# A change to a kernel

A Trainium2 kernel in Tile. Each change is traced through the code before it is run; then its result is given, and at the end why.

## The inputs

From the reference program:

~~~python
D_MODEL = 1024
BATCH = 1
SEQ = 1024
DEPTH = 2
DEC_BATCH = 1
DEC_SEQ = 64
PAST_LEN = 128
CHUNK = 64
N_EVEN = (DEPTH + 1) // 2
N_ODD = DEPTH // 2
A_WIDTH = D_MODEL // 2
A_HEAD_DIM = 64
A_HEADS = A_WIDTH // A_HEAD_DIM
A_DECAY_LORA = 64
A_ICL_LORA = 64
A_GATE_LORA = 128
A_PROJ = 3 * A_WIDTH + A_DECAY_LORA + A_ICL_LORA + A_GATE_LORA
A_NORM_EPS = 64e-5
B_VWIDTH = D_MODEL // 2
B_KWIDTH = B_VWIDTH // 2
B_HEADS = 4
B_KEY_DIM = B_KWIDTH // B_HEADS
B_VAL_DIM = B_VWIDTH // B_HEADS
B_GATE_LORA = 16
B_GATE_NORM = 16.0
B_PROJ = 2 * B_KWIDTH + 2 * B_VWIDTH + B_GATE_LORA
MIX_PROJ = A_PROJ + B_PROJ
C_HEAD_DIM = 64
C_HEADS = D_MODEL // C_HEAD_DIM
C_PAST_CHUNKS = 8
C_PAST_ROWS = C_PAST_CHUNKS * CHUNK
C_BAND = C_PAST_ROWS + CHUNK
C_REL_CLIP = 128
FFN_HIDDEN = ((8 * D_MODEL + 3 * 256 - 1) // (3 * 256)) * 256
LN_EPS = 1e-5
DEEPNORM_ALPHA = (2.0 * DEPTH) ** 0.25
DEEPNORM_BETA = (8.0 * DEPTH) ** -0.25
NEG_INF = -1e30
F32 = jnp.float32
~~~

The reference program's inputs, by name, type and shape:

~~~text
x_prompt: float32 [1, 1024, 1024]
x_sample: float32 [1, 64, 1024]
state_a_wkv: float32 [1, 1, 8, 64, 64]
state_a_shift: float32 [1, 1, 1792]
state_b_gla: float32 [1, 1, 4, 64, 128]
cache_c_k: float32 [1, 1, 16, 128, 64]
cache_c_v: float32 [1, 1, 16, 128, 64]
w_in_mix: float32 [1, 1024, 3344]
a_mu: float32 [1, 1792]
a_w0: float32 [1, 512]
a_w2: float32 [1, 64, 512]
a_a0: float32 [1, 512]
a_a2: float32 [1, 64, 512]
a_g2: float32 [1, 128, 512]
a_k_k: float32 [1, 512]
a_k_a: float32 [1, 512]
a_r_k: float32 [1, 8, 64]
a_ln_w: float32 [1, 512]
a_ln_b: float32 [1, 512]
b_alpha_up: float32 [1, 16, 256]
b_alpha_bias: float32 [1, 256]
b_norm_w: float32 [1, 128]
w_out_mix: float32 [1, 1024, 1024]
c_w_qkv: float32 [1, 1024, 3072]
c_rel_bias: float32 [1, 16, 257]
c_w_o: float32 [1, 1024, 1024]
ln1_w: float32 [2, 1024]
ln1_b: float32 [2, 1024]
ln2_w: float32 [2, 1024]
ln2_b: float32 [2, 1024]
ffn_w_in: float32 [2, 1024, 5632]
ffn_w_out: float32 [2, 2816, 1024]
~~~

## The kernel

This version passes the check below. Parts that the changes do not touch are left out, as marked.

~~~python
from contextlib import ExitStack
from types import SimpleNamespace
import numpy as np
import concourse.bass as bass
import concourse.tile as tile
from concourse import mybir
F32 = mybir.dt.float32
F32R = mybir.dt.float32r
U8 = mybir.dt.uint8
AF = mybir.ActivationFunctionType
ALU = mybir.AluOpType
PS = bass.MemoryType.PSUM
DR = bass.MemoryType.DRAM
D = 1024
# ... lines 15 to 68 left out
class Kern:
# ... lines 70 to 76 left out
    def load_w(self, src, shape):
        nc = self.nc
        raw = self.wp.tile(shape, F32, tag="wr", name="wr", bufs=2)
        self.last_w = nc.sync.dma_start(raw, src).ins
        hi = self.wp.tile(shape, F32R, tag="wh", name="wh", bufs=self.WB)
        lo = self.wp.tile(shape, F32R, tag="wl", name="wl", bufs=self.WB)
# ... lines 83 to 104 left out
    def gemm_ts(self, ps, ws, hi, lo, kts, cols):
        n = len(kts)
        for i, kt in enumerate(kts):
# ... lines 108 to 110 left out
            self.T.matmul(ps, xh, wl, start=False, stop=(lo is None and i == n - 1))
            if lo is not None:
# ... lines 113 to 122 left out
    def setup(self):
        nc, tc, ctx = self.nc, self.tc, self.ctx
        self.WB = 4
# ... lines 126 to 130 left out
        self.wp = ctx.enter_context(tc.tile_pool(name="wp", bufs=2))
# ... lines 132 to 148 left out
        self.NSL, self.slot = 4, 0
# ... lines 150 to 170 left out
    def load_xt(self, hf, src=None, kts=range(8), cols=None, pool=None):
        x, cs = self.xt[hf], cols or slice(0, self.N[hf])
        n = cs.stop - cs.start
        for kt in kts:
            raw = pool.tile([128, n], F32, tag="yr", name="yraw", bufs=8) if pool else self.wp.tile([128, n], F32, tag="wr", name="xraw", bufs=2)
            self.nc.sync.dma_start(raw, self.a[f"xt{hf}"][:, kt, cs] if src is None else src[kt, :, cs])
# ... lines 177 to 242 left out
    def inproj_rwkv(self, hf, pool, w0={}):
        nc, V, A, G, T = self.nc, self.V, self.A, self.G, self.T
        n, c0 = self.N[hf], self.base[hf]
        for ct in (4, 5, 6, 7, 12, 13, 0, 8, 1, 9, 2, 10, 3, 11):
# ... lines 247 to 250 left out
            if ct < 12:
                which, p = ct // 4, ct % 4
                nc.sync.dma_start(self.rkv_d[which, p, :, c0 : c0 + n], xs)
                if which == 1:
# ... lines 255 to 267 left out
            elif ct == 12:
# ... lines 269 to 453 left out
    def rw2(self, sp, u):
# ... lines 455 to 472 left out
        t0 = sp.tile([128, n, 128], F32, tag="t0", name="t0", bufs=1)
# ... lines 474 to 479 left out
        nc.sync.dma_start(t0, self.mats(self.t_d[sl], n))
        u.btt = sp.tile([128, n, 2, 64], F32, tag="btt", name="btt", bufs=3)
        ttt = u.btt[:, :, 0, :]
        for h in range(2):
            A.copy(ttt[QH[h]], t0[QH[h], :, QH[h]])
# ... lines 485 to 491 left out
        for l in range(2):
# ... lines 493 to 496 left out
            if l == 0:
                A.copy(ys, pY)
                for c in range(n):
                    T.matmul(pZ[:, c, :], t0[:, c, :], ys[:, c, :], start=True, stop=True)
# ... lines 501 to 506 left out
    def state(self, sp, p, src=None):
        s = sp.tile([64, 2, 64], F32, tag=f"S{p}", name="S", bufs=2)
        if src is None:
# ... lines 510 to 516 left out
        def st(tag, w, bufs=2, rows=128):
# ... lines 518 to 538 left out
        bs, mv, rstd = st("bs", 12)[:W], st("mv", 4)[:W], st("rstd", 2)[:W]
        u.on = on = st("on", 128)[:W]
# ... lines 541 to 556 left out
        py = self.sbank("py")
# ... lines 558 to 563 left out
    def rwkv(self, hf, sp, n, src, S):
# ... lines 565 to 574 left out
        def three(i):
# ... lines 576 to 580 left out
            elif hf == 0 and c0 == PA - 64 * n:
# ... lines 582 to 651 left out
            G.tensor_tensor(rstd, rstd, self.mhalf, op=ALU.pow)
            A.mul(on, on, rstd)
            ps = self.sbank("gpy")
            T.transpose(ps[:, 256:384], on, self.ident)
            y = sp.tile([128, 2, 64], F32, tag="gy", name="gy", bufs=2)
            V.scalar_tensor_tensor(y, ps[:, 256:384].rearrange("p (h s) -> p h s", h=2), self.gnwh, sg[:, :, cs],
                                   op0=ALU.mult, op1=ALU.mult)
            nc.sync.dma_start(self.yg_d[4 + 2 * p : 6 + 2 * p, :, y0 + 64 * c : y0 + 64 * c + 64].rearrange("k p t -> p k t"), y)
        return S
    def gla(self, hf, sp, n, S):
        nc = self.nc
        def tile(p):
            return sp.tile([128, 128], F32, tag=f"gS{p}", name="gS", bufs=2)
        if S is None:
            S = [None, None]
            for p in range(2):
                s = tile(p)
                nc.sync.dma_start(s, self.a["gla0"][p])
                s = self.gla_unit(sp, p, 1, self.base[0] + SMP, s, SMP)
                nc.sync.dma_start(self.a["s_gla"][p], s)
                S[p] = tile(p)
                self.G.memset(S[p], 0.0)
                yield
        for c in range(0, (PA, NB)[hf] // 64, n):
            for p in range(2):
                S[p] = self.gla_unit(sp, p, n, self.base[hf] + 64 * c, S[p], 64 * c)
                yield
        if hf == 0:
            for p in range(2):
                nc.sync.dma_start(self.gla_d[p], S[p])
    def toks(self, hf):
        n = self.N[hf]
        t = [(i, 128 * i, min(128, n - 128 * i)) for i in range((n + 127) // 128)]
        return [t[i] for i in (2, 0, 3, 1, 4)] if self.paired and hf else t
    def load_acc(self, hf, src, pool):
        acc = {}
        for i, t0, m in self.toks(hf):
            acc[i] = pool.tile([128, D], F32, tag="acc", name="acc", bufs=len(self.toks(hf)))
            self.nc.sync.dma_start(acc[i][:m], src[self.base[hf] + t0 : self.base[hf] + t0 + m, :])
        return acc
    def tsg(self, hf, acc, wsrc, pairs, hi, lo, first, after=None, packed=None, between=None):
        def load(nh):
            ws = []
            for pr in pairs:
                h_, l_ = self.load_w(wsrc(nh, pr), [128, 2, 512])
                ws += [(h_[:, j, :], l_[:, j, :]) for j in range(2)]
            return ws
        kts = [2 * pr + j for pr in pairs for j in range(2)]
        def part(ws, nh, i, t0, m):
            two = packed and m == 64
            ps = self.bank()
            if two:
                self.gemm_ts(ps, ws, packed, None, kts, lambda x: x[:, 0:128])
            else:
                self.gemm_ts(ps[:m], ws, hi, lo, kts, lambda x: x[:, t0 : t0 + m])
            a = acc[i][:m, 512 * nh : 512 * nh + 512]
            if first:
                self.V.scalar_tensor_tensor(a, a, ALPHA, ps[:m], op0=ALU.mult, op1=ALU.add)
            else:
                self.V.tensor_tensor(a, a, ps[:m], op=ALU.add)
            if two:
                self.V.tensor_tensor(a, a, ps[m:], op=ALU.add)
        if after is None or between:
            for nh in range(2):
                ws = load(nh)
                for i, t0, m in self.toks(hf):
# ... lines 718 to 724 stand in the diff
            for i, t0, m in self.toks(hf):
                for nh in range(2):
                    part(ws[nh], nh, i, t0, m)
                after(i)
    def pack(self, pool):
        xt = self.xt[0]
        xs = pool.tile([128, 8, 128], F32R, tag="xpk", name="xpk", bufs=1)
        self.A.copy(xs[:, :, 0:64], xt.hi[:, :, SMP:])
        self.G.tensor_copy(xs[:, :, 64:128], xt.lo[:, :, SMP:])
        return lambda kt: xs[:, kt, :]
    def proj(self, hf, acc, wname, after, pool=None, between=None):
        xt = self.xt[hf]
# ... lines 737 to 743 stand in the diff
            self.nc.sync.dma_start(gb[:, j, :], bass.AP(tensor=src.tensor, offset=src.offset + layer * D, ap=[[0, 128], [1, D]]))
        V, A, G, T = self.V, self.A, self.G, self.T
        xt = self.xt[hf]
        def tile(i):
            t0 = 128 * i
            m = min(128, self.N[hf] - t0)
            a = acc[i][:m]
            halves = []
            bs = self.ap.tile([128, 2, 6], F32, tag="bs", name="bs", bufs=2)[:m]
            for j in range(2):
                V.bn_stats(bs[:, j, :], a[:, 512 * j : 512 * j + 512])
            mv = self.ap.tile([128, 2], F32, tag="mv", name="mv", bufs=2)[:m]
            V.bn_aggr(mv, bs)
            rstd = self.ap.tile([128, 1], F32, tag="rstd", name="rstd", bufs=2)[:m]
            G.tensor_scalar(rstd, mv[:, 1:2], 1.0, 1e-5, op0=ALU.mult, op1=ALU.add)
            G.tensor_tensor(rstd, rstd, self.mhalf[:m], op=ALU.pow)
            for j in range(2):
                c = slice(512 * j, 512 * j + 512)
                V.scalar_tensor_tensor(a[:, c], a[:, c], mv[:, 0:1], gb[:m, 0, c], op0=ALU.subtract, op1=ALU.mult)
                if j == 0:
                    A.mul(a[:, c], a[:, c], rstd)
                    G.tensor_tensor(a[:, c], a[:, c], gb[:m, 1, c], op=ALU.add)
                else:
                    V.scalar_tensor_tensor(a[:, c], a[:, c], rstd, gb[:m, 1, c], op0=ALU.mult, op1=ALU.add)
                if transpose:
                    ps = self.tpsum()
                    for k in range(4):
                        kt = 4 * j + k
                        T.transpose(ps[:, m * k : m * k + m], a[:, 128 * kt : 128 * kt + 128], self.ident[:m, :m])
                    p3 = ps[:, : 4 * m].rearrange("p (k t) -> p k t", k=4)
                    ks, ts = slice(4 * j, 4 * j + 4), slice(t0, t0 + m)
                    if sums is None:
                        self.split(xt.hi[:, ks, ts], xt.lo[:, ks, ts], p3)
                    else:
# ... lines 778 to 784 stand in the diff
    def ffn(self, hf, layer, acc, hp, after, last=None):
        n, xt, V, A = self.N[hf], self.xt[hf], self.V, self.A
        hs = {}
        done = 0
        for j in range(NHT):
            wg = self.load_w(self.a["w_fi"][layer, j], [128, 8, 128])
            wu = self.load_w(self.a["w_fi"][layer, NHT + j], [128, 8, 128])
            sg = self.banks(hf)
            self.gemm_ws(wg, xt, sg)
            t = hp.tile([128, n], F32, tag="ht", name="ht", bufs=2)
            for ps, c0, w in sg:
                A.activation(t[:, c0 : c0 + w], ps, AF.Tanh, scale=0.5)
                V.scalar_tensor_tensor(t[:, c0 : c0 + w], t[:, c0 : c0 + w], 1.0, ps, op0=ALU.add, op1=ALU.mult)
            su = self.banks(hf)
            self.gemm_ws(wu, xt, su)
            for ps, c0, w in su:
                V.scalar_tensor_tensor(t[:, c0 : c0 + w], t[:, c0 : c0 + w], 0.5, ps, op0=ALU.mult, op1=ALU.mult)
            hh = hp.tile([128, SMP + 128 if hf == 0 else n], F32R, tag="hh", name="hh", bufs=self.HB)
            hl = hp.tile([128, SMP if hf == 0 else n], F32R, tag="hl", name="hl", bufs=self.HB)
            A.copy(hh[:, :n], t)
            m = hl.shape[1]
            V.tensor_tensor(hl, t[:, :m], hh[:, :m].bitcast(F32), op=ALU.subtract)
            if hf == 0:
                V.tensor_tensor(hh[:, n : n + 64], t[:, m:n], hh[:, m:n].bitcast(F32), op=ALU.subtract)
            hs[j] = (hh, hl)
            end = j + 1
            if end in self.GROUPS:
                self.tsg(hf, acc, lambda nh, pr: self.a["w_fo"][layer, nh, pr], range(done // 2, end // 2),
                         lambda kt: hs[kt][0], lambda kt: hs[kt][1], done == 0, after() if end == NHT else None,
                         (lambda kt: hs[kt][0][:, SMP : SMP + 128]) if hf == 0 else None, last)
                for i in range(done, end):
                    del hs[i]
                done = end
            yield j
    def s_operands(self, pool, tmp):
        V, A = self.V, self.A
        hi, lo = self.xt[1].hi, self.xt[1].lo
        H = slice(0, 320), slice(320, 640)
        K = slice(0, 4), slice(4, 8)
        x = {"A11": [(t[:, K[0], H[0]]) for t in (hi, lo)], "A12": [(t[:, K[1], H[0]]) for t in (hi, lo)],
             "A22": [(t[:, K[1], H[1]]) for t in (hi, lo)], "S1": [(t[:, K[0], H[1]]) for t in (hi, lo)]}
        for n in ("S2", "S3", "S4"):
            x[n] = [pool.tile([128, 4, 320], F32R, name=n + p, tag=n + p) for p in "hl"]
        held = set()
        def put(n, cs, src, eng=None):
            self.split(x[n][0][:, :, cs], x[n][1][:, :, cs], src, eng)
        def chunk(q, p):
            cs = slice(64 * (q % 5), 64 * (q % 5) + 64)
            own, other = (("A11", "A12"), ("S1", "A22"))[:: 1 if q < 5 else -1]
            here = (q + 5) % 10 in held
            for n, src in zip(own, p):
                if n != "S1" or not here:
                    put(n, cs, src)
            if not here:
                held.add(q)
                return
            def tmp_(n):
                return tmp.tile([128, 4, 64], F32, tag=n, name=n, bufs=1)
            def back(n, t):
                V.tensor_tensor(t, x[n][0][:, :, cs].bitcast(F32), x[n][1][:, :, cs].bitcast(F32), op=ALU.add)
                return t
            c, s, t = tmp_("sc"), tmp_("ss"), tmp_("st")
            u, v = tmp_("su"), s
            if q < 5:
                a11, a12 = p
                back("S1", c)
                V.tensor_tensor(s, c, back("A22", t), op=ALU.add)
            else:
                a11, a12 = back("A11", t), None
                A.copy(c, p[0])
                V.tensor_tensor(s, p[1], c, op=ALU.add)
            put("S1", cs, s, self.G)
            V.tensor_tensor(c, a11, c, op=ALU.subtract)
            put("S3", cs, c, self.G)
            V.tensor_tensor(u, s, a11, op=ALU.subtract)
            put("S2", cs, u, self.G)
            V.tensor_tensor(v, a12 or back("A12", t), u, op=ALU.subtract)
            put("S4", cs, v, self.G)
        def sums(i, p1, p2):
            for e in range(2):
                chunk(2 * i + e, [p[:, :, 64 * e : 64 * e + 64] for p in (p1, p2)])
        return x, sums
    def s_weights(self, j, layer, turn):
        V, A, G, nc = self.V, self.A, self.G, self.nc
# ... lines 869 to 875 stand in the diff
            hi, lo = turn("wh", F32R)[:, :m], turn("wl", F32R)[:, :m]
            A.copy(hi, src)
            V.tensor_tensor(lo, src, hi.bitcast(F32), op=ALU.subtract)
            for i, n in enumerate(names):
                B[n] = hi[:, 4 * i : 4 * i + 4], lo[:, 4 * i : 4 * i + 4]
        put(("B11", "B21"), g)
        G.tensor_tensor(g[:, b1], u[:, b1], g[:, b1], op=ALU.subtract)
        G.tensor_tensor(u[:, b1], u[:, b2], u[:, b1], op=ALU.subtract)
        put(("B22",), u[:, b2])
        G.tensor_tensor(u[:, b2], u[:, b2], g[:, b1], op=ALU.subtract)
        put(("T3", "T2"), u)
# ... lines 887 to 897 stand in the diff
                for kt in range(4):
                    T.matmul(ps, wh[:, kt, :], xh[:, kt, :], start=(first and kt == 0), stop=False, skip_group_check=True)
                    T.matmul(ps, wh[:, kt, :], xl[:, kt, :], start=False, stop=False, skip_group_check=True)
                    T.matmul(ps, wl[:, kt, :], xh[:, kt, :], start=False, stop=(kt == 3), skip_group_check=True)
            def tmp(n, w=320):
                return hp.tile([128, w], F32, tag=n, name=n, bufs=2)
            t = tmp("ht", 640)
            t1, t2 = t[:, :320], t[:, 320:]
            c1, c2, c3 = tmp("c1"), tmp("c2"), tmp("c3")
            product(pa, "A11", "B11", True)
            A.copy(c1, pa)
            product(pc, "S1", "T1", True)
            product(pb, "S2", "T2", True)
            V.tensor_tensor(c1, pb, c1, op=ALU.add)
            V.tensor_tensor(c2, pc, c1, op=ALU.add)
            product(pd, "S3", "T3", True)
            V.tensor_tensor(c3, pd, c2, op=ALU.add)
            product(pe, "S4", "B22", True)
            V.tensor_tensor(c2, pe, c2, op=ALU.add)
            product(pa, "A12", "B21", False)
            A.activation(t1, pa, AF.Tanh, scale=0.5)
            V.scalar_tensor_tensor(t1, t1, 1.0, pa, op0=ALU.add, op1=ALU.mult)
            G.tensor_tensor(t1, t1, c2, op=ALU.mult)
            product(pd, "A22", "T4", False)
            V.tensor_tensor(c1, pd, c1, op=ALU.add)
            A.activation(t2, c1, AF.Tanh, scale=0.5)
            V.scalar_tensor_tensor(t2, t2, 1.0, c1, op0=ALU.add, op1=ALU.mult)
            G.tensor_tensor(t2, t2, c3, op=ALU.mult)
            hh, hl = hidden(j)
            A.activation(hh, t, AF.Copy, scale=0.5)
            V.scalar_tensor_tensor(hl, t, 0.5, hh.bitcast(F32), op0=ALU.mult, op1=ALU.subtract)
            hs[j] = hh, hl
            end = j + 1
            if end in self.GROUPS:
                self.tsg(1, acc, lambda nh, pr: self.a["w_fo"][layer, nh, pr], range(done // 2, end // 2),
                         lambda kt: hs[kt][0], lambda kt: hs[kt][1], done == 0, after() if end == NHT else None)
                for i in range(done, end):
                    del hs[i]
                done = end
    def bias_setup(self, pool):
        nc = self.nc
        r = pool.tile([128, NA], F32, tag="ht", name="r", bufs=2)[0:16, 0:384]
        nc.sync.dma_start(r[:, 127:384], self.a["rel_flip"])
        self.V.tensor_copy(r[:, 0:127], r[:, 127:128].to_broadcast([16, 127]))
        nc.sync.dma_start(self.brow_d, r)
    def bias_copies(self, h):
        self.nc.sync.dma_start(self.bias_d[h], self.brow_d[h : h + 1, :].to_broadcast([128, 384]))
    def cache_setup(self, pool):
        nc, T = self.nc, self.T
        for q in range(4):
            cv = pool.tile([128, 4, 64], F32, tag="ck", name="cv", bufs=1)
            nc.sync.dma_start(cv, self.a["ck_v"][4 * q : 4 * q + 4].rearrange("h t d -> t h d"))
            hl = pool.tile([128, 4, 2, 64], F32R, tag="ckh", name="cvh", bufs=1)
            self.split(hl[:, :, 0, :], hl[:, :, 1, :], cv)
            nc.sync.dma_start(self.vd[1024:1152, 512 * q : 512 * q + 512], hl.rearrange("t h l d -> t (h l d)").bitcast(F32))
        for q in range(2):
            ck = pool.tile([128, 8, 64], F32, tag="ck", name="ck", bufs=1)
            nc.sync.dma_start(ck, self.a["ck_k"][8 * q : 8 * q + 8].rearrange("h t d -> t h d"))
            ps = self.tpsum()
            for k in range(4):
                T.transpose(ps[:, 128 * k : 128 * k + 128], ck[:, 2 * k : 2 * k + 2, :].rearrange("t h d -> t (h d)"), self.ident)
            hi = pool.tile([128, 512], F32R, tag="ckh", name="ckh", bufs=1)
            lo = pool.tile([128, 512], F32R, tag="ckl", name="ckl", bufs=1)
            self.split(hi, lo, ps)
            for l, t in ((0, hi), (1, lo)):
                nc.sync.dma_start(self.kd[l, 512 * q : 512 * q + 512, 1024:1152].rearrange("(k p) t -> p k t", p=128),
                                  t.bitcast(F32).rearrange("p (k t) -> p k t", k=4))
    def kcols(self, hf):
        return [(0, PA, 0), (SMP, 64, 1152)] if hf == 0 else [(0, NB, PA)]
    def qk(self, hf, hp, pool, bufs):
        nc, V, A, T, n, xt = self.nc, self.V, self.A, self.T, self.N[hf], self.xt[hf]
        c0 = self.base[hf]
        for ct in (hp, 8 + hp):
# ... lines 971 to 993 left out
            if hf == 0:
# ... lines 995 to 997 left out
                nc.sync.dma_start(self.a["s_k"][2 * hp : 2 * hp + 2].rearrange("h t d -> t h d"),
                                  kt.rearrange("t (h d) -> t h d", h=2))
            else:
# ... lines 1001 to 1004 left out
                for h in range(2):
                    nc.sync.dma_start(self.a["p_k"][2 * hp + h].rearrange("(j t) d -> t j d", j=4), kt[:, :, h, :])
    def vproj(self, hf, pool, bufs):
        nc, A, V, xt = self.nc, self.A, self.V, self.xt[hf]
        packed = self.pack(pool) if hf == 0 else None
        for nh in range(2):
# ... lines 1011 to 1014 left out
            for i, t0, m in self.toks(hf):
# ... lines 1016 to 1021 left out
                else:
                    self.gemm_ts(ps, ws, xt.h, xt.l, list(range(8)), lambda x: x[:, t0 : t0 + m])
                    f = None
                if hf == 1:
                    r0 = PA + t0
                    dst = self.a["p_v"][8 * nh : 8 * nh + 8, r0 - 512 : r0 - 512 + m, :] if r0 >= 512 else None
                elif t0 == SMP:
                    r0 = 1152
                    dst = self.a["s_v"][8 * nh : 8 * nh + 8]
                else:
                    r0, dst = t0, None
                hl = pool.tile([128, 8, 2, 64], F32R, tag="vh", name="vh", bufs=bufs)
                self.split(hl[:m, :, 0, :], hl[:m, :, 1, :], (ps if f is None else f)[:m].rearrange("t (h d) -> t h d", h=8))
                nc.sync.dma_start(self.vd[r0 : r0 + m, 1024 * nh : 1024 * nh + 1024], hl[:m].rearrange("t h l d -> t (h l d)").bitcast(F32))
                if dst is not None:
                    if f is None:
# ... lines 1038 to 1040 left out
    def attention(self, hf, hp, sp, parts=None):
# ... lines 1042 to 1049 left out
        vs = slice(256 * hp, 256 * hp + 256)
# ... lines 1051 to 1057 left out
        tiles = []
        for q in range((PA, NB)[hf] // 128):
            qt = q + kt0 * hf
            tiles.append((128 * q, 128, [(k, 128 * k, 128) for k in range(max(0, qt - 4), qt + 1)]))
        groups = [tiles[:3], tiles[3:]] if hf else [tiles, [(SMP, 64, [(kt0, PA, 128), (kt0 + 1, PA + 128, 64)])]]
        for h in range(2):
            rows = slice(128 * hp + 64 * h, 128 * hp + 64 * h + 64)
# ... lines 1065 to 1075 left out
            bd = self.bias_d[2 * hp + h]
# ... lines 1077 to 1081 left out
            for grp in groups:
                ng, first = len(grp), grp[0][2][0][0]
                if parts is None:
                    ph, pl = (sp.tile([128, 9, 128], F32R, tag=t, name=t, bufs=self.PB) for t in ("ph", "pl"))
                else:
                    ph, pl = parts[self.turn % len(parts)]
                    self.turn += 1
                for i, (q0, m, keys) in enumerate(grp):
                    nk = sum(kk for _, _, kk in keys)
                    k0 = keys[0][1]
                    b0 = bw - nk if m == 128 else bw - 256
                    qc = slice(q0, q0 + m)
                    np_ = 2 if nk > 512 else 1
                    w = nk // np_
                    sps = self.at_ps.tile([128, 2, 512], F32, tag="s", name="sps", bufs=1)
                    for pz in range(np_):
                        kc = slice(k0 + w * pz, k0 + w * pz + w)
                        T.matmul(sps[:m, pz, :w], qs[:, 0, qc], ks[:, kc], start=True, stop=False)
                        T.matmul(sps[:m, pz, :w], qs[:, 1, qc], ks[:, kc], start=False, stop=True)
                    s = sp.tile([128, bw], F32, tag="s", name="s", bufs=self.QB)
                    mx = sp.tile([128, 4], F32, tag="mx", name="mx", bufs=2)
                    V.tensor_tensor_reduce(
                        s[:m, :nk].rearrange("p (z w) -> p z w", z=np_), sps[:m, :np_, :w],
                        bias[:m, b0 : b0 + nk].rearrange("p (z w) -> p z w", z=np_), 1.0, NEG * 3,
                        op0=ALU.add, op1=ALU.max, accum_out=mx[:m, 0:1])
                    V.tensor_scalar(mx[:m, 1:2], mx[:m, 0:1], -1.0, None, op0=ALU.mult)
                    A.activation(s[:m, :nk], s[:m, :nk], AF.Exp, bias=mx[:m, 1:2], accum_out=mx[:m, 2:3])
                    V.reciprocal(mx[:m, 3:4], mx[:m, 2:3])
                    G.tensor_scalar(s[:m, :nk], s[:m, :nk], mx[:m, 3:4], None, op0=ALU.mult)
                    for j0 in range(0, len(keys), 4):
                        js = keys[j0 : j0 + 4]
                        tp = self.at_ps.tile([128, 512], F32, tag="t", name="tp", bufs=3)
                        for j, (k, _, kk) in enumerate(js):
                            T.transpose(tp[:kk, 128 * j : 128 * j + m], s[:m, 128 * (j0 + j) : 128 * (j0 + j) + kk], self.ident[:m, :m])
                        cnt = len(js)
                        a0 = (js[0][0] - first) * ng + i
                        if m == 128:
                            ops = [(slice(a0, a0 + (cnt - 1) * ng + 1, ng), slice(0, cnt), 128)]
                        else:
                            ops = [(slice(j, j + 1), slice(j, j + 1), kk) for j, (k, _, kk) in enumerate(js)]
                        for dst, src, kk in ops:
                            t3 = tp[:kk].rearrange("p (j q) -> p j q", q=128)[:, src, :m]
                            hi = ph[:kk, dst, :m]
                            A.copy(hi, t3)
                            V.tensor_tensor(pl[:kk, dst, :m], t3, hi.bitcast(F32), op=ALU.subtract)
                op = self.at_ps.tile([128, 512], F32, tag="t", name="op", bufs=3)
                cover = {}
                for i, (q0, m, keys) in enumerate(grp):
                    for k, _, kk in keys:
                        cover.setdefault(k, []).append((i, m, kk))
                order = sorted(cover, key=lambda k: -len(cover[k]))
                for x, k in enumerate(order):
                    i0, (i1, m, kk) = cover[k][0][0], cover[k][-1]
                    a0 = (k - first) * ng
                    wv = vt[:kk, k, h, :]
                    oo = op[:, 128 * i0 : 128 * i1 + m]
                    for l, p in enumerate((ph, pl)):
                        pp = p[:kk, a0 + i0 : a0 + i1 + 1, :m]
                        T.matmul(oo, wv, pp, start=(x + l == 0), stop=(x + l == len(order)))
                q0 = grp[0][0]
                q1 = grp[-1][0] + grp[-1][1]
                t = sp.tile([64, 384], F32, tag="ot", name="ot", bufs=1)
                A.copy(t[:, : q1 - q0], op[64:128, : q1 - q0])
                V.tensor_tensor(o[64 * h : 64 * h + 64, q0:q1], op[0:64, : q1 - q0], t[:, : q1 - q0], op=ALU.add)
        if hf == 0:
            self.split(xt.h(hp), xt.l(hp), o)
        else:
            nc.scalar.dma_start(self.og_d[hp], o)
    def run(self):
        nc, tc, a = self.nc, self.tc, self.a
        self.setup()
        self.wkv_d = self.dp.tile([4, 128, 64], F32, name="wkv_d", tag="wkv_d")
# ... lines 1154 to 1160 stand in the diff
        mc = es_scan.enter_context(tc.tile_pool(name="mc", bufs=1, side="right"))
        es_yr = ExitStack()
        yp = es_yr.enter_context(tc.tile_pool(name="yr", bufs=1))
        w0 = {4: self.load_w(a["w_in"][4], [128, 8, 128])}
        self.load_xt(0, pool=yp)
        for ct in (5, 6):
            w0[ct] = self.load_w(a["w_in"][ct], [128, 8, 128])
        one = es_one.enter_context(tc.tile_pool(name="one", bufs=1))
        self.mixer_consts(mc, one)
        self.inproj_rwkv(0, one, w0)
        sc = es_scan.enter_context(tc.tile_pool(name="sc", bufs=1, side="right"))
        self.IF = 4
        r = self.rwkv(0, sc, 2, None, [])
        for _ in range(4):
            next(r)
        self.inproj_gla(0, one)
        g = self.gla(0, sc, 1, None)
        for _ in r:
            next(g, None)
        for _ in g:
            pass
        self.xt[1] = self.xt_tiles_in(es_one.enter_context(tc.tile_pool(name="xb", bufs=1, side="right")), 8 - NA * 8 // NB)
        self.load_xt(1)
        self.inproj_gla(1, one)
        self.inproj_rwkv(1, one)
        nc.sync.dma_start(a["s_shift"].rearrange("c p -> p c"), self.shS)
        nc.sync.dma_start(a["p_shift"].rearrange("c p -> p c"), self.shP)
        es_one.close()
        self.load_xt(0, self.yg_d, (4, 5, 6, 7, 0, 1, 2, 3), pool=yp)
        es_yr.close()
        self.ap = self.ctx.enter_context(tc.tile_pool(name="ap", bufs=1))
        es_a = ExitStack()
        pa = es_a.enter_context(tc.tile_pool(name="accA", bufs=1))
        acc0 = self.load_acc(0, a["x"], pa)
        xd = lambda hf: (lambda t0, m: self.x_d[self.base[hf] + t0 : self.base[hf] + t0 + m, :])
        gS = []
        for p in range(2):
            s = sc.tile([128, 128], F32, tag=f"gS{p}", name="gS", bufs=2)
            nc.sync.dma_start(s, self.gla_d[p])
            gS.append(s)
        S = []
        g = self.gla(1, sc, 1, gS)
        r = self.rwkv(1, sc, 2, self.wkv_d, S)
        for _ in range(self.PRE):
            next(r)
            next(g)
        self.proj(0, acc0, "w_om", self.layer_norm(0, acc0, "ln1", 0), pa)
        for _ in r:
            next(g, None)
        for _ in g:
            pass
        hp = es_a.enter_context(tc.tile_pool(name="hpA", bufs=1))
        for j in self.ffn(0, 0, acc0, hp, lambda: self.layer_norm(0, acc0, "ln2", 0, xd(0))):
            if j == 6:
                self.bias_setup(hp)
            if 12 <= j < 20:
                for h in range(2 * j - 24, 2 * j - 22):
                    self.bias_copies(h)
            if j == 8:
                with tc.tile_pool(name="as", bufs=1) as asp:
                    self.cache_setup(asp)
        for p in range(4):
            self.wkv_out(sc, S[p], a["p_wkv"][2 * p : 2 * p + 2])
        for p in range(2):
            nc.sync.dma_start(a["p_gla"][p], gS[p])
        es_a.close()
        es_scan.close()
        self.both = True
        xbp = self.ctx.enter_context(tc.tile_pool(name="xb2", bufs=1, side="right"))
        self.xt[1] = self.xt_tiles(xbp, 1)
        es_b = ExitStack()
        accp = es_b.enter_context(tc.tile_pool(name="accB", bufs=1))
        with tc.tile_pool(name="qp", bufs=1) as qp:
            self.vproj(0, qp, 2)
            for hp in range(8):
                if hp == self.JX:
                    with tc.tile_pool(name="yr1", bufs=1, side="right") as yp:
                        self.load_xt(1, self.yg_d, (4, 5, 6, 7, 0, 1, 2, 3), pool=yp)
                    acc1 = self.load_acc(1, a["x"], accp)
                self.qk(0, hp, qp, 2)
        es_ps.close()
        es_at = ExitStack()
        self.at_ps = es_at.enter_context(tc.tile_pool(name="atps", bufs=1, space=PS))
        self.tpsum = lambda: self.at_ps.tile([128, 512], F32, tag="t", name="tps", bufs=3)
        self.proj(1, acc1, "w_om", self.layer_norm(1, acc1, "ln1", 0))
        with tc.tile_pool(name="at0", bufs=1, side="right") as atp:
            for hp in range(8):
                self.attention(0, hp, atp)
        hp = es_b.enter_context(tc.tile_pool(name="hpB", bufs=1))
        f = self.ffn(1, 0, acc1, hp, lambda: self.layer_norm(1, acc1, "ln2", 0, xd(1)))
        for _ in range(self.JO):
            next(f)
        accA = self.ctx.enter_context(tc.tile_pool(name="accA1", bufs=1, side="right"))
        acc0 = self.load_acc(0, self.x_d, accA)
        with tc.tile_pool(name="xs", bufs=1, side="right") as xsp:
            self.proj(0, acc0, "w_o", self.layer_norm(0, acc0, "ln1", 1), xsp)
        for _ in f:
            pass
        es_b.close()
        es_a = ExitStack()
        with tc.tile_pool(name="at1", bufs=1, side="right") as atp:
            es_p = ExitStack()
            pp = es_p.enter_context(tc.tile_pool(name="pp", bufs=1, side="right"))
            pp = [pp.tile([128, 18, 128], F32R, tag=t, name=t, bufs=1) for t in ("ph", "pl")]
            with tc.tile_pool(name="vp1", bufs=1, side="right") as qp:
                self.vproj(1, qp, 2)
            with tc.tile_pool(name="qp1", bufs=1, side="right") as qp:
                for hp in range(8):
                    self.qk(1, hp, qp, 2)
                    if hp in self.AQ:
                        self.attention(1, self.AQ.index(hp), atp, [pp])
            es_p.close()
# ... lines 1273 to 1280 stand in the diff
                    next(f)
        es_at.close()
        self.gp2 = self.ctx.enter_context(tc.tile_pool(name="gp2", bufs=1, space=PS))
        self.tpsum = self.bank
        for j in f:
            if j == self.JM:
                accp = self.ctx.enter_context(tc.tile_pool(name="accB1", bufs=1, side="right"))
                self.xt[1] = self.xt_tiles(xbp, 1)
                with tc.tile_pool(name="yr2", bufs=1, side="right") as yp, tc.issue_after(self.last_w):
                    self.load_xt(1, self.og_d, (4, 5, 6, 7, 0, 1, 2, 3), pool=yp)
                self.paired = True
# ... lines 1292 to 1298 stand in the diff
        spaces = [[t.rearrange("p k t -> p (k t)")[:, NB * i : NB * i + NB] for t in (self.xt[0].hi, self.xt[0].lo)] for i in range(5)]
        turns = {"wr": 0, "wh": 0, "wl": 0}
        def turn(kind, dt):
# ... lines 1302 to 1313 stand in the diff
    d = {"x": x}
    xt = x.T.reshape(8, 128, NA + NB).transpose(1, 0, 2)
    d["xt0"], d["xt1"] = xt[:, :, :NA], xt[:, :, NA:]
    def ws(w):
        return w.reshape(8, 128, -1, 128).transpose(2, 1, 0, 3)
    def ts(w):
        return w.reshape(w.shape[0] // 256, 2, 128, -1, 512).transpose(3, 0, 2, 1, 4)
    wi = g("w_in_mix")[0]
    ga = 1792
    d["w_in"] = ws(np.concatenate([wi[:, :ga], wi[:, ga : ga + 512], wi[:, ga + 1040 :]], 1))
    d["w_gv"] = ts(wi[:, ga + 512 : ga + 1024])[0]
    d["w_xa"] = wi[:, ga + 1024 : ga + 1040].reshape(8, 128, 16).transpose(1, 0, 2)
    d["up2"] = np.concatenate([g("b_alpha_up")[0]] * 2, 0)
    col = lambda v: v.reshape(-1, 128).T
    d["vec"] = np.concatenate(
        [col(g(n).reshape(-1)) for n in ("a_mu", "a_w0", "a_a0", "a_k_k", "a_k_a", "a_r_k")]
        + [col(g(n).reshape(-1)) for n in ("a_ln_w", "a_ln_b", "b_alpha_bias", "b_norm_w", "state_a_shift")], 1)
    z = np.zeros((64, 512), np.float32)
    d["w2z"] = np.concatenate([g("a_w2")[0], z], 0)
    d["a2z"] = np.concatenate([z, g("a_a2")[0]], 0)
    d["g2"] = g("a_g2")[0]
    d["wkv0"] = g("state_a_wkv").reshape(8, 64, 64).transpose(0, 2, 1).reshape(4, 128, 64)
    d["gla0"] = g("state_b_gla").reshape(2, 128, 128)
    d["w_om"] = ts(g("w_out_mix")[0])
    wq = g("c_w_qkv")[0]
    d["w_qk"] = ws(wq[:, :2048])
    d["w_v"] = ts(wq[:, 2048:])
    d["w_o"] = ts(g("c_w_o")[0])
    d["rel_flip"] = g("c_rel_bias")[0][:, ::-1]
    d["ck_k"], d["ck_v"] = g("cache_c_k").reshape(16, 128, 64), g("cache_c_v").reshape(16, 128, 64)
    d["w_fi"] = np.stack([ws(w) for w in g("ffn_w_in")])
    d["w_fo"] = np.stack([ts(w) for w in g("ffn_w_out")])
    for n in ("ln1_w", "ln1_b", "ln2_w", "ln2_b"):
        d[n] = g(n)
    for n, c in make_consts().items():
        d["c_" + n] = c
    return {n: np.ascontiguousarray(v) for n, v in d.items()}
OUTS = (("y_p", (D, D)), ("y_s", (64, D)), ("p_wkv", (8, 64, 64)), ("p_shift", (14, 128)), ("p_gla", (2, 128, 128)),
        ("p_k", (16, 512, 64)), ("p_v", (16, 512, 64)), ("s_wkv", (8, 64, 64)), ("s_shift", (14, 128)),
        ("s_gla", (2, 128, 128)), ("s_k", (16, 64, 64)), ("s_v", (16, 64, 64)))
SHAPES = ((1, 1024, D), (1, 64, D), (1, 1, 8, 64, 64), (1, 1, 1792), (1, 1, 4, 64, 128), (1, 1, 16, 512, 64),
          (1, 1, 16, 512, 64), (1, 1, 8, 64, 64), (1, 1, 1792), (1, 1, 4, 64, 128), (1, 1, 16, 64, 64), (1, 1, 16, 64, 64))
def kernel(**inputs):
    import concourse.bacc as bacc
    from concourse.bass_utils import run_bass_kernel_spmd
    nc = bacc.Bacc("TRN2", target_bir_lowering=False, num_devices=1)
    arrays, aps = {}, {}
    for n, arr in layout(inputs).items():
        arrays[f"in_{n}"] = arr
        aps[n] = nc.dram_tensor(f"in_{n}", arr.shape, mybir.dt.from_np(arr.dtype), kind="ExternalInput").ap()
    for i, (n, shape) in enumerate(OUTS):
        aps[n] = nc.dram_tensor(f"out_{i}_dram", shape, F32, kind="ExternalOutput").ap()
    with tile.TileContext(nc, schedule_with_timeline_sim=True) as tc, ExitStack() as ctx:
        Kern(ctx, tc, aps).run()
    r = run_bass_kernel_spmd(nc, [arrays], core_ids=[0])
    return tuple(np.asarray(r.results[0][f"out_{i}_dram"]).reshape(s) for i, s in enumerate(SHAPES))
~~~

## The check

Each version is built for the chip and then run in the instruction-level simulator with its race detector on. The run must end, and the outputs must be finite and agree with the reference within bounds. A version can fail by a data race, a semaphore race, a deadlock, NaN or inf, wrong values, a read of memory that it has not written, or a refusal by the build. The simulator fills memory that was never written with NaN and refuses most reads of bytes that still belong to an earlier tile. Tile gives a tile its slot at its first write; tiles of one tag take their slots in the order in which the code first writes them, while other ready work may be reordered; a deadlock over slots is found when the kernel is built. The race detector takes semaphore waits and drains, with what follows from them, as order. Queue order serves between TensorE's matmuls and transposes, except in the row-tile case below; on another engine it does not order a compute instruction's write after an earlier compute instruction's read, whatever the distance. It also counts as data races, when nothing orders them, two engines on one PSUM bank and 32-partition quadrant, reads included; two matmuls from different row tiles of one tiling mode into one bank and quadrant; and two Pool instructions in which different Q7 cores both read or both write the same 16 partitions, the cores being counted from each operand's start partition. A wait on an engine's compute instruction covers its earlier compute instructions. Most reads of SBUF or PSUM bytes last written under another tensor's name are refused, padding included.

## Change 1, to the kernel above

~~~diff
--- before.py
+++ after.py
@@ -718,7 +718,7 @@
                     part(ws, nh, i, t0, m)
                     if after and nh:
                         if between is not True:
-                            between()
+                            between(i)
                         after(i)
         else:
             ws = [load(nh) for nh in range(2)]
@@ -737,7 +737,7 @@
         packed = self.pack(pool) if pool else None
         for i, g in enumerate((1, 0)):
             self.tsg(hf, acc, lambda nh, pr: self.a[wname][nh, pr], (2 * g, 2 * g + 1), xt.h, xt.l, i == 0, after if i else None, packed, between)
-    def layer_norm(self, hf, acc, which, layer, out=None, transpose=True, sums=None):
+    def layer_norm(self, hf, acc, which, layer, out=None, transpose=True, sums=None, later=None):
         gb = self.ap.tile([128, 2, D], F32, tag="gb", name="gb", bufs=1)
         for j, s in enumerate("wb"):
             src = self.a[f"{which}_{s}"]
@@ -778,7 +778,9 @@
                         halves.append(p3)
             if sums is not None:
                 sums(i, *halves)
-            if out is not None:
+            if out is not None and later is not None:
+                later.append(lambda: self.nc.sync.dma_start(out(t0, m), a))
+            elif out is not None:
                 self.nc.sync.dma_start(out(t0, m), a)
         return tile
     GROUPS = (4, 8, 12, 16, 18, 22)
@@ -869,7 +871,7 @@
         B = {}
         g, u = (turn("wr", F32) for _ in range(2))
         for t, c in ((g, j), (u, NHT + j)):
-            nc.sync.dma_start(t, self.a["w_fi"][layer, c])
+            self.last_w = nc.sync.dma_start(t, self.a["w_fi"][layer, c]).ins
         b1, b2 = slice(0, 4), slice(4, 8)
         def put(names, src):
             m = src.shape[1]
@@ -887,11 +889,15 @@
         G.tensor_tensor(g[:, b2], g[:, b2], u[:, b2], op=ALU.subtract)
         put(("T1", "T4"), g)
         return B
-    def s_ffn(self, layer, acc, x, hp, hidden, turn, after):
+    def s_ffn(self, layer, acc, x, hp, hidden, turn, after, later):
         V, A, G, T = self.V, self.A, self.G, self.T
         hs, done = {}, 0
         for j in range(NHT):
             B = self.s_weights(j, layer, turn)
+            if j == 1:
+                with self.tc.issue_after(self.last_w):
+                    for store in later:
+                        store()
             pa, pb, pc, pd, pe = (self.bank()[:, :320] for _ in range(5))
             def product(ps, xn, bn, first):
                 (xh, xl), (wh, wl) = x[xn], B[bn]
@@ -1154,7 +1160,7 @@
         self.gla_d = self.dp.tile([2, 128, 128], F32, name="gla_d", tag="gla_d")
         self.JX = 6
         self.PB, self.QB, self.turn, self.AQ = 1, 2, 0, (1, 4)
-        self.HB, self.PRE, self.JO, self.JM = 5, 4, 16, 14
+        self.HB, self.PRE, self.JO, self.JM = 5, 4, 16, 17
         es_scan, es_one, es_ps = ExitStack(), ExitStack(), ExitStack()
         self.sp_ps = es_ps.enter_context(tc.tile_pool(name="scps", bufs=1, space=PS))
         self.tpsum = lambda: self.sbank("tps")
@@ -1273,8 +1279,9 @@
             ph, pl = (xbp.tile([128, 40, 128], F32R, tag=t, name=t, bufs=1) for t in ("xh1", "xl1"))
             parts = [(ph[:, o : o + 18], pl[:, o : o + 18]) for o in (0, 18)]
             hp = es_a.enter_context(tc.tile_pool(name="hpA1", bufs=1))
+            later = []
             outA = lambda t0, m: a["y_s"] if t0 == SMP else a["y_p"][t0 : t0 + m, :]
-            f = self.ffn(0, 1, acc0, hp, lambda: self.layer_norm(0, acc0, "ln2", 1, outA, transpose=False), True)
+            f = self.ffn(0, 1, acc0, hp, lambda: self.layer_norm(0, acc0, "ln2", 1, outA, transpose=False, later=later), True)
             for hp in range(len(self.AQ), 8):
                 self.attention(1, hp, atp, parts)
                 for _ in range(2):
@@ -1292,7 +1299,7 @@
                 acc1 = self.load_acc(1, self.x_d, accp)
                 xs, sums = self.s_operands(self.ctx.enter_context(tc.tile_pool(name="sx", bufs=1, side="right")),
                                            self.ctx.enter_context(tc.tile_pool(name="st", bufs=1, side="right")))
-                self.proj(1, acc1, "w_o", self.layer_norm(1, acc1, "ln1", 1, sums=sums), between=lambda: next(f, None))
+                self.proj(1, acc1, "w_o", self.layer_norm(1, acc1, "ln1", 1, sums=sums), between=lambda i: next(f) if i < 4 else None)
         es_a.close()
         hp = self.ctx.enter_context(tc.tile_pool(name="hpB1", bufs=1))
         outB = lambda t0, m: a["y_p"][PA + t0 : PA + t0 + m, :]
@@ -1302,12 +1309,12 @@
             n = turns[kind]
             turns[kind] += 1
             if kind == "wr":
-                pool, tag, bufs = ((self.wp, "wr", 2), (accA, "acc", 4))[n // 2 % 2]
+                pool, tag, bufs = ((self.wp, "wr", 2), (accA, "acc", 4))[n > 3 and n // 2 % 2]
             else:
-                pool, tag, bufs = (((self.wp, kind, self.WB),) * 4 + ((hp, kind, 1), (accA, "acc", 4)))[n % 6]
+                pool, tag, bufs = (((self.wp, kind, self.WB),) * 4 + ((hp, kind, 1), (accA, "acc", 4)))[n % 6 if n > 11 else n % 5]
             return pool.tile([128, 8, 128], dt, tag=tag, name=kind, bufs=bufs)
         self.s_ffn(1, acc1, xs, hp, lambda j: spaces[j % 5], turn,
-                   lambda: self.layer_norm(1, acc1, "ln2", 1, outB, transpose=False))
+                   lambda: self.layer_norm(1, acc1, "ln2", 1, outB, transpose=False), later)
 def layout(inputs):
     g = lambda n: np.asarray(inputs[n])
     x = np.concatenate([g("x_prompt")[0, :PA], g("x_sample")[0], g("x_prompt")[0, PA:]], 0)
~~~

### Trace

1. Hunks in order.
 - tsg: `between()` becomes `between(i)`.
 - layer_norm: gains `later`. With it set, the output DMA becomes a stored lambda.
 - s_weights: records `self.last_w`.
 - s_ffn: takes `later` and emits the stores at `j == 1` under `issue_after`.
 - run: `JM` goes from 14 to 17.
 - run: `later = []`, passed to the ffn(0, 1) norm.
 - run: the `between` lambda becomes `next(f) if i < 4 else None`.
 - turn: indices change for wr (pool wp or accA) and for wh/wl (wp, hp, accA).
 - run: `later` is passed to s_ffn.

2. Sizes. `H` is two slices of 320, so NB = 640, PA = 384 and N[0] = 448. toks(0) gives 4 tiles (128, 128, 128, 64). toks(1) gives 5, and with `self.paired` they come in order 2, 0, 3, 1, 4. FFN_HIDDEN = 2816, so there are 22 hidden tiles, which matches the last entry of `GROUPS`.

3. Is the deferred lambda bound to the right tile? `t0`, `m` and `a` are locals of one call of `tile(i)`, and `a` is not rebound in it. Four closures hold four separate tiles.

4. Do acc0's slots survive until the stores? Accumulator tag "acc" in accA has 4 slots of 4 KiB, all held by acc0.
 - Each j asks for two wr tiles: n = 0, 1 at j=0, then 2, 3 at j=1. `n > 3 and ...` gives False, index 0, wp. n = 4, 5 gives 0, wp. n = 6, 7 at j=3 is the first use of accA.
 - Each j makes four puts, so wh/wl numbers are 0-3 at j=0, 4-7 at j=1 and 8-11 at j=2. Under n % 5 these reach only wp, or hp at 4 and 9. n = 12 gives 12 % 6 = 0, and accA first comes at n = 17, j=4.
 - The stores are emitted at j=1 after s_weights(1), before any new accA tile in the code. acc0's release therefore includes them.

5. Do wh slots suffice? j=0 holds 4 of 4 in wp. j=1 holds hp plus 3 in wp, whose predecessors were read by j=0's products earlier in the code. j=2 uses wp (8), hp (9), wp (10, 11), and hp's single slot was last read by j=1's products. No cycle arises here. The wr pairs in wp at j=0, 1, 2 follow each other, with all reads of g and u inside their own s_weights.

6. `issue_after(self.last_w)` at j=1 names the sync DMA for u of j=1. The stores are also sync DMAs and come after it in the code, and that load needs nothing from them. The edge points forward only.

7. How far has `f` run when `j == self.JM`? The attention loop runs hp = 2..7, six trips of two `next(f)`, yielding j = 0..11. The `for j in f` loop then yields 12, 13, and so on. At j = 17 it enters the block, and 18, 19, 20, 21 remain.

8. In proj only the second tsg has `after`, so `between(i)` runs at nh = 1 for i = 2, 0, 3, 1, 4. The calls give j=18 at i=2, j=19 at i=0, j=20 at i=3, j=21 at i=1 and None at i=4. Does `next(f)` raise StopIteration? Exactly four yields remain, so it does not, and the outer loop then ends normally.

9. What does j=21 do inside `between(1)`? There end = 22 is NHT, so `after()` is called: `self.layer_norm(0, acc0, "ln2", 1, ...)`. Its first line is `gb = self.ap.tile([128, 2, D], F32, tag="gb", name="gb", bufs=1)`, followed by the sync loads. The ln1 norm for acc1 was built as an argument of proj, before any of this, and holds the one slot of tag "gb".
 - ln1's gb has been read for i = 2, 0, 3. Its reads by `after(1)` and `after(4)` are still to come in the code, since `between(i)` precedes `after(i)`.
 - In the earlier version the five calls gave j = 15..19. j=21 then ran after proj, when all reads of ln1's gb stood earlier in the code.

10. Can the scheduler escape by running after(1) and after(4) early? ln2's gb can take its slot only once ln1's gb is released, that is, once those two norms have read it. Those norms need an mv tile: `mv = self.ap.tile([128, 2], F32, tag="mv", name="mv", bufs=2)`.
 - Inside j=21 the tsg has `between` True, so it calls `after(i)` for all four acc0 tiles. Four ln2 mv tiles therefore precede after(1)'s mv in tag order.
 - ln2 mv 0 and mv 1 can be written, as bn_stats and bn_aggr need no gb. Their release needs `V.scalar_tensor_tensor(a[:, c], a[:, c], mv[:, 0:1], gb[:m, 0, c], ...)`, which needs ln2's gb.
 - ln2 mv 2 finds both slots held, mv 3 stands behind it, and after(1)'s mv is fifth.

11. The cycle is closed: ln2 gb waits for release of ln1 gb; that waits for after(1); after(1) waits for an mv slot behind ln2 mv 2; mv 2 waits for mv 0, whose last reader needs ln2 gb. No reordering permitted by first-write order within a tag breaks it.

12. Remaining places. `xt[0]` is read by ffn(0, 1) up to j=21, still before `spaces` is written in s_ffn. The longer life of acc0 adds no bytes. The hh/hl tiles (HB = 5) keep their groups of at most four. None of these comes ahead of the cycle.

13. Weighing: the deferred stores and the new turn indices fit together. The move of JM to 17 pulls the last ffn step, with its own gb, into the middle of the other norm while the tag has one slot. That is independent of timing, and slot deadlocks are found while the kernel is built. The forecast is a deadlock over the gb and mv slots.

Verdict before the run: it deadlocks (chance of passing: 4 in 100).

### Result

The version deadlocked.

~~~text
DeadlockException: Deadlock detected!
Tile wr_29265 (needed by I-29267, InstDMACopy from kernel.py::874) is waiting for a slot of tag 'acc' of pool 'accA1' (bufs=4); all of that tag's slots are held by acc_20265, acc_20267, acc_20269, acc_20271.
Tile gb_28547 (needed by I-28548, InstDMACopy from kernel.py::744) is waiting for a slot of tag 'gb' (without tag= or offset=, a tile's tag is its name) of pool 'ap' (bufs=1); all of that tag's slots are held by gb_27802.
Tile wr_28999 (needed by I-29001, InstDMACopy from kernel.py::874) is waiting for a slot of tag 'wr' (without tag= or offset=, a tile's tag is its name) of pool 'wp' (bufs=2); all of that tag's slots are held by wr_28868, wr_28869.
Tile bs_28736 (needed by I-28737, InstBNStats from kernel.py::754) is waiting for a slot of tag 'bs' (without tag= or offset=, a tile's tag is its name) of pool 'ap' (bufs=2); all of that tag's slots are held by bs_28699, bs_28723.
Tile mv_28702 (needed by I-28703, InstBNStatsAggregate from kernel.py::756) is waiting for a slot of tag 'mv' (without tag= or offset=, a tile's tag is its name) of pool 'ap' (bufs=2); all of that tag's slots are held by mv_28648, mv_28675.
Tile wh_28883 (needed by I-28885, InstTensorCopy from kernel.py::879) is waiting for a slot of tag 'wh' (without tag= or offset=, a tile's tag is its name) of pool 'wp' (bufs=4); all of that tag's slots are held by wh_28059, wh_28066, wh_28872, wh_28878.
If the tiles on a line above must be live at the same time, raise bufs= for their tag or give some of them another tag.
  line 1373, in kernel: with tile.TileContext(nc, schedule_with_timeline_sim=True) as tc, ExitStack() as ctx:
~~~

## Trying a fix

Steps 9 to 11 found it: gb_28547 is ln2's and gb_27802 ln1's; mv_28702, behind mv_28648 and mv_28675, closes the cycle. `JM` at 17 set it off. A repair must leave j=21 until after proj; `JM` 16 does so without a second gb slot.

~~~diff
--- before.py
+++ after.py
@@ -1161,5 +1161,5 @@
         self.JX = 6
         self.PB, self.QB, self.turn, self.AQ = 1, 2, 0, (1, 4)
-        self.HB, self.PRE, self.JO, self.JM = 5, 4, 16, 17
+        self.HB, self.PRE, self.JO, self.JM = 5, 4, 16, 16
         es_scan, es_one, es_ps = ExitStack(), ExitStack(), ExitStack()
         self.sp_ps = es_ps.enter_context(tc.tile_pool(name="scps", bufs=1, space=PS))
~~~

The block now starts at j=16, and the four calls for i = 2, 0, 3, 1 give j = 17 to 20. Step j=21 and its gb come after every ln1 read in the code, so gb and mv slots pass forward only. No tile grows. The nested group ending at 18 needs one weight pair per half, fewer than the old group ending at 16. The deferred stores and the new turn indices, untested so far, carry the remaining risk. Chance of passing: 88 in 100.

The patched version passed the check.

The run confirms that with `JM` at 16 the build finds no slot cycle and every check passes; it was not run on a chip. The patch cures the fault for the check, since j=21 now stands after `proj`. It gives up one step of the move to 17 and the placing of j=21 among `proj`'s tiles. The try's "must" is too strict: a second slot for gb, where the memory allows it, would also take away ln2's wait for ln1's gb; that was not run. Deferred stores and turn indices passed together with it; no run tested either alone.

## Why change 1 failed

The deciding rule is that a tag's slots go in code order of first writes and come free only after the last access, read or write. It is a stated rule of the builder, and the message agrees with it. Before the change, j=21 ran after `proj`, so all reads of ln1's gb stood earlier in the code.

One link is missing from the trace and the try. `after(1)` needs a bs tile before its mv, and that tag also has `bufs=2`. bs_28699 and bs_28723 belong, by the order of names, to the third and fourth ln2 tiles, whose mv tiles cannot be written. bs_28736, likely `after(1)`'s, stops behind them. The waits on 'wr', 'wh' and 'acc' are likely consequences.

On a chip. The build stops while the instructions are being ordered, so no program exists and nothing reaches a chip.

The trace in hindsight. The real cause was reached. Step 9 decided it, on the counts of steps 7 and 8; steps 10 and 11 close the cycle through mv. They leave out the bs tag, where `after(1)` is likely stopped before its mv.

The patched version keeps the deferred stores, the `issue_after` edge and the new `turn` indices, and it passes. That bears out the conclusions of steps 3 to 6 for these hunks together: the 'acc' and 'wh' waits in the message are no separate faults. The trace named no second fault, and none showed.

To carry over. When a generator is interleaved into another phase and its start index moves, count which yield lands in each call. If a step asks for a tag whose slots are all held by tiles that the surrounding phase still reads later in the code, follow every tag that those later readers share with the step, and check whether its slots let the readers run first.
